# A change to a kernel

A Trainium2 kernel in Tile. Each change is traced through the code before it is run; then its result is given, and at the end why.

## The inputs

From the reference program:

~~~python
D_MODEL = 2048
BATCH = 1
SEQ = 512
DEPTH = 1
DEC_BATCH = 1
DEC_SEQ = 32
PAST_LEN = 128
CHUNK = 64
MEM_LEN = 256
RET_HEADS = 8
RET_HEAD_DIM = 128
RET_WIDTH = RET_HEADS * RET_HEAD_DIM
GMLP_GROUPS = 4
GMLP_GROUP_DIM = 128
GMLP_WIDTH = GMLP_GROUPS * GMLP_GROUP_DIM
GMLP_CHUNK = 128
XA_HEADS = 4
XA_HEAD_DIM = 128
XA_WIDTH = XA_HEADS * XA_HEAD_DIM
MIX_WIDTH = RET_WIDTH + GMLP_WIDTH + XA_WIDTH
IN_WIDTH = 4 * RET_WIDTH + 3 * GMLP_WIDTH + 2 * XA_WIDTH
ROPE_BASE = 10000.0
EPS = 1e-6
kernel_name = "hybrid_retention_gmlp_memxattn_stream_step"
_first_inputs = setup_inputs
_narrow_inputs = setup_inputs
_drawn_inputs = setup_inputs
def setup_inputs(seed: int = 0) -> dict:
    key = jax.random.key(seed)
    ks = jax.random.split(key, 20)
    f32 = jnp.float32
    nrm = lambda k, shape, scale: jax.random.normal(k, shape, f32) * scale
    return {
        "x_prompt": nrm(ks[0], (BATCH, SEQ, D_MODEL), 1.0),
        "x_sample": nrm(ks[1], (DEC_BATCH, DEC_SEQ, D_MODEL), 1.0),
        "mem_prompt": nrm(ks[2], (BATCH, MEM_LEN, D_MODEL), 1.0),
        "state_ret": nrm(ks[3], (DEPTH, DEC_BATCH, RET_HEADS, RET_HEAD_DIM, RET_HEAD_DIM), 0.5),
        "cache_mem_k": nrm(ks[4], (DEPTH, DEC_BATCH, MEM_LEN, XA_HEADS, XA_HEAD_DIM), 1.0),
        "cache_mem_v": nrm(ks[5], (DEPTH, DEC_BATCH, MEM_LEN, XA_HEADS, XA_HEAD_DIM), 1.0),
        "g_norm": 1.0 + nrm(ks[6], (DEPTH, D_MODEL), 0.02),
        "w_in": nrm(ks[7], (DEPTH, D_MODEL, IN_WIDTH), D_MODEL ** -0.5),
        "g_ret": 1.0 + nrm(ks[8], (DEPTH, RET_WIDTH), 0.02),
        "g_gmlp": 1.0 + nrm(ks[9], (DEPTH, GMLP_WIDTH), 0.02),
        "w_s": nrm(ks[10], (DEPTH, GMLP_GROUPS, GMLP_CHUNK, GMLP_CHUNK), GMLP_CHUNK ** -0.5),
        "b_s": 1.0 + nrm(ks[11], (DEPTH, GMLP_GROUPS, GMLP_CHUNK), 0.02),
        "g_mem": 1.0 + nrm(ks[12], (DEPTH, D_MODEL), 0.02),
        "w_mem_kv": nrm(ks[13], (DEPTH, D_MODEL, 2 * XA_WIDTH), D_MODEL ** -0.5),
        "w_out": nrm(ks[14], (DEPTH, MIX_WIDTH, D_MODEL), MIX_WIDTH ** -0.5),
        "g_final": 1.0 + nrm(ks[15], (D_MODEL,), 0.02),
    }
def setup_inputs(seed=0):
    import zlib
    import numpy as np
    out = dict(_first_inputs(seed))
    spreads = {}
    factors = {}
    for name, (base, spread) in spreads.items():
        noise = np.random.default_rng([zlib.crc32(name.encode()), seed]).standard_normal(out[name].shape)
        drawn = base * np.exp(spread * noise) if base else spread * noise
        out[name] = __import__('jax').numpy.asarray(drawn.astype(out[name].dtype))
    for name, factor in factors.items():
        out[name] = (out[name] * factor).astype(out[name].dtype)
    return out
def setup_inputs(seed=0):
    out = dict(_narrow_inputs(seed))
    wider = {'g_ret': 9.13, 'g_gmlp': 3.22, 'b_s': 11.68, 'g_mem': 3.26, 'g_final': 3.09}
    for name, times in wider.items():
        mean = out[name].mean()
        out[name] = (mean + times * (out[name] - mean)).astype(out[name].dtype)
    return out
def setup_inputs(seed=0):
    import zlib
    import numpy as np
    out = dict(_drawn_inputs(seed))
    spreads = {}
    factors = {}
    for name, (base, spread) in spreads.items():
        noise = np.random.default_rng([zlib.crc32(name.encode()), seed]).standard_normal(out[name].shape)
        drawn = base * np.exp(spread * noise) if base else spread * noise
        out[name] = __import__('jax').numpy.asarray(drawn.astype(out[name].dtype))
    for name, factor in factors.items():
        out[name] = (out[name] * factor).astype(out[name].dtype)
    return out
~~~

## The kernel

This version passes the check below. Parts that the changes do not touch are left out, as marked.

~~~python
from contextlib import ExitStack
from itertools import chain, zip_longest
import concourse.bass as bass
import concourse.tile as tile
from concourse import mybir
from concourse._compat import with_exitstack
F32 = mybir.dt.float32
F32R = mybir.dt.float32r
AF = mybir.ActivationFunctionType
ALU = mybir.AluOpType
AX = mybir.AxisListType
P = 128
D = 2048
KT = 16
TP = 512
TS = 32
T = TP + TS
TH = T // 2
RH = 8
GG = 4
XH = 4
MEM = 256
EPS = 1e-6
DH = 128
KS = 8
# ... lines 26 to 28 left out
PAIRS = ([(f"xa{h}", C_AQ + h * P, C_AG + h * P) for h in range(XH)]
# ... lines 30 to 32 left out
NO = 8
CAT = (["xa0", "xa1", "xa2", "xa3", "r4", "r5", "g0", "g2"] + ["r0", "r1", "r2", "r3", "r6", "r7", "g1", "g3"])
ORDER = [n for n, _, _ in PAIRS] + [f"o{i}" for i in range(NO)]
K_ID, K_TRI, K_KA, K_KD, K_KS, K_QD, K_QD2, K_COS, K_SIN, K_ALL = (
    0, 128, 256, 264, 272, 280, 288, 296, 840, 1384)
G_MEM, G_NORM, G_RET, G_FIN, G_ALL = 0, KT, 2 * KT, 2 * KT + RH, 3 * KT + RH
def constant_table():
# ... lines 40 to 48 left out
    t[:64, K_COS:K_COS + T] = np.cos(ang)
    t[64:, K_COS:K_COS + T] = np.cos(ang)
    t[:64, K_SIN:K_SIN + T] = -np.sin(ang)
    t[64:, K_SIN:K_SIN + T] = np.sin(ang)
    g = np.array(GAMMA, np.float64)[None, :]
    s = DH ** -0.5
# ... lines 55 to 57 left out
    t[:, K_KS:K_KS + RH] = s * g ** (TS - 1 - jj)
    t[:, K_QD:K_QD + RH] = g ** (jj + 1)
# ... lines 60 to 62 left out
def step_kernel(ctx: ExitStack, tc: tile.TileContext, a, o):
    nc = tc.nc
    fixed = [True]
    def put(instruction):
        if fixed[0]:
            tc.keep_in_program_order(instruction)
    def copy(out, in_, scale=1.0):
        put(nc.scalar.activation(out=out, in_=in_, func=AF.Copy, scale=scale))
    def tt(out, in0, in1, op):
        put(nc.vector.tensor_tensor(out=out, in0=in0, in1=in1, op=op))
    def stt(out, in0, scalar, in1, op0, op1):
        put(nc.vector.scalar_tensor_tensor(out=out, in0=in0, scalar=scalar, in1=in1, op0=op0, op1=op1))
    def matmul(out, lhsT, rhs, start, stop, **more):
        put(nc.tensor.matmul(out, lhsT=lhsT, rhs=rhs, start=start, stop=stop, **more))
    const = ctx.enter_context(tc.tile_pool(name="const", bufs=1))
    wp = ctx.enter_context(tc.tile_pool(name="wp", bufs=3))
    ap = ctx.enter_context(tc.tile_pool(name="ap", bufs=1))
    dp = ctx.enter_context(tc.tile_pool(name="dp", bufs=1, space=bass.MemoryType.DRAM))
    pmm = ctx.enter_context(tc.tile_pool(name="pmm", bufs=2, space=bass.MemoryType.PSUM))
    psm = ctx.enter_context(tc.tile_pool(name="psm", bufs=2, space=bass.MemoryType.PSUM))
    ct = const.tile([P, K_COS], F32, name="ct")
    gall = const.tile([P, G_ALL], F32, name="gall")
# ... lines 85 to 90 stand in the diff
    cat = [dp.tile([P, 2, KS, TH], F32, name=f"cat{i}") for i in range(2)]
    cats = {b: dp.tile([P, KS, TH], F32, name=f"cat{b}") for b in ("S1", "S2", "S3", "S4")}
    def halves(x):
        return x.rearrange("p (g t) -> p g t", g=2)
    def keep(name, x):
        k = CAT.index(name)
        nc.sync.dma_start(out=cat[k // KS][:, :, k % KS], in_=halves(x))
    def acc(tag, name):
        return pmm.tile([P, 512], F32, tag=tag, name=name)
    def small(name):
        return psm.tile([P, 1024], F32, tag="sm", name=name)
    def tokens(t):
        return P if t < 4 else TS
    def token_tiles(t0, t1):
        return [(t, min(t + P, t1)) for t in range(t0, t1, P)]
    def rsqrt(out, in_, n):
        nc.gpsimd.tensor_tensor(out=out, in0=in_, in1=mhalf[0:n, 0:1].to_broadcast([n, in_.shape[1]]), op=ALU.pow)
    def split(hi, lo, src):
        copy(hi, src)
        tt(lo, src, hi.bitcast(F32), ALU.subtract)
    A = {}
    def new_block(b, name):
        at = "S3" if b == "21" else b
        if b == "S4":
            t = ap.tile([P, 2, KS, TH], F32R, tag="S4", name=f"{name}S4")
            A[b] = [t[:, 0], t[:, 1]]
        else:
            A[b] = [ap.tile([P, KS, TH], F32R, tag=f"{at}{u}", name=f"{name}{b}{u}") for u in "hl"]
        return A[b]
    def raw_weight(name):
        return wp.tile([P, KS, 2, P], F32, tag="raw", name=name, bufs=3)
    def unit(name, shape=None):
        shape = shape or [P, KS, P]
        return (wp.tile(shape, F32R, tag="whi", name=f"h_{name}", bufs=3), wp.tile(shape, F32R, tag="wlo", name=f"l_{name}", bufs=3))
    W = {}
    def load_half(i, half):
# ... lines 127 to 136 stand in the diff
        r1, r2 = w[0], w[1]
        if key == "t2":
            tt(r1[:, :, 0, :], r1[:, :, 1, :], r1[:, :, 0, :], ALU.subtract)
            w["T2"] = wp.tile([P, KS, P], F32, tag="tmp", name=f"{name}T2", bufs=1)
            tt(w["T2"], r2[:, :, 1, :], r1[:, :, 0, :], ALU.subtract)
            return w["T2"]
        if key == "t1":
            tt(r2[:, :, 0, :], r2[:, :, 0, :], w["T2"], ALU.subtract)
            return r1[:, :, 0, :]
        if key == "t3":
            tt(r1[:, :, 1, :], r2[:, :, 1, :], r1[:, :, 1, :], ALU.subtract)
            return r1[:, :, 1, :]
# ... lines 149 to 155 stand in the diff
    def begin():
        if len(begun) < len(units):
            name, key = units[len(begun)]
            load_half(ORDER.index(name), 0)
            load_half(ORDER.index(name), 1)
            src = sources(name, key)
            u = unit(f"{name}{key}")
            copy(u[0], src)
            begun.append((src, u))
    def ahead():
        if done[0] < len(units):
            if done[0] == len(begun):
                begin()
            name, key = units[done[0]]
            src, u = begun[done[0]]
            tt(u[1], src, u[0].bitcast(F32), ALU.subtract)
            W[name][key] = u
            done[0] += 1
            begin()
    def multiply(ps, w, x, start, middle=None):
        for k in range(KS):
            if middle and k == 3:
                middle()
            for j, (ww, xx) in enumerate(((w[0], x[0]), (w[0], x[1]), (w[1], x[0]))):
                matmul(ps[:, 0:TH], lhsT=ww[:, k, :], rhs=xx[:, k, :], start=start and k == 0 and j == 0,
                                 stop=k == KS - 1 and j == 2, skip_group_check=True)
    def product(ps, name, key, b, start, middle=None):
        ahead()
        multiply(ps, W[name][key], A[b], start, middle)
    def part(name):
        return wp.tile([P, TH], F32, tag="part", name=name, bufs=3)
    def project(name, make, other=iter(()), drain=True):
        i = ORDER.index(name)
        load_half(i + 1, 0)
        x0 = make(f"{name}_0")
        y, x = acc("Y", f"{name}y"), acc("X", f"{name}x")
        product(y, name, "11", "11", True)
        u1 = part(f"{name}u1")
        copy(u1, y[:, 0:TH])
        next(other, None)
        product(x, name, "21", "12", True)
        tt(x0[:, 0:TH], u1, x[:, 0:TH], ALU.add)
        next(other, None)
        product(y, name, "t2", "S2", False)
        u2 = part(f"{name}u2")
        copy(u2, y[:, 0:TH])
        next(other, None)
        z = acc("X", f"{name}z")
        product(z, name, "t1", "S1", True)
        p5 = part(f"{name}p5")
        copy(p5, z[:, 0:TH])
        next(other, None)
        product(y, name, "t3", "S3", False)
        x1 = make(f"{name}_1")
        tt(x1[:, TH:T], p5, y[:, 0:TH], ALU.add)
        load_half(i + 1, 1)
        next(other, None)
        product(z, name, "22", "S4", False)
        tt(x1[:, 0:TH], u2, z[:, 0:TH], ALU.add)
        next(other, None)
        product(y, name, "t4", "22", False)
        copy(x0[:, TH:T], y[:, 0:TH])
        if drain:
            for _ in other:
                pass
        return x0, x1
    def together(*parts):
# ... lines 223 to 229 stand in the diff
            matmul(ps[0:t1 - t0, at + i:at + i + 1], lhsT=x[:, t0:t1], rhs=ones[:, 0:1], start=start and i == 0, stop=stop,
                             skip_group_check=True)
    def token_factors(sums, name):
        n, m = sums.shape
        r = const.tile([P, 8], F32, tag="factors", name=name, bufs=2)
        put(nc.vector.tensor_scalar(out=r[0:n, 0:m], in0=sums, scalar1=1.0 / D, scalar2=EPS, op0=ALU.mult, op1=ALU.add))
        rsqrt(r[0:n, 0:m], r[0:n, 0:m], n)
        return r
    def diagonals(r, n, m, pool, name):
        d = pool.tile([n, m, n], F32, name=name)
        tt(d, ident[0:n, 0:n].unsqueeze(1).to_broadcast([n, m, n]), r[0:n, 0:m].unsqueeze(2).to_broadcast([n, m, n]),
           ALU.mult)
        return d
    def to_all_partitions(ps, d):
        n, m, _ = d.shape
        for i in range(0, m, 4):
            k = min(4, m - i)
            matmul(ps[:, i * n:(i + k) * n], lhsT=ones[0:n, :], rhs=d[0:n, i:i + k].rearrange("p i t -> p (i t)"),
                   start=True, stop=True)
# ... lines 249 to 251 left out
    warm = small("warm")
    for _ in range(11):
        matmul(warm[:, 0:P], lhsT=ones, rhs=ones, start=True, stop=True)
    def plain(name, end, between):
        ps = {}
        for j, (k, c, g) in enumerate(((0, 0, 0), (0, 1, 0), (0, 1, 1), (0, 0, 1), (1, 0, 0), (1, 1, 0), (1, 1, 1), (1, 0, 1))):
            if j % 2 == 0:
                ahead()
            if k == 0:
                ps[c, g] = acc("YX"[j % 2], f"{name}p{j}")
            multiply(ps[c, g], W[name][f"{k + 1}{c + 1}"], A[f"{g + 1}{k + 1}"], k == 0)
            if k == 1:
                end(c, g, ps[c, g])
            between(j)
    with tc.tile_pool(name="mkv", bufs=1, reuse_waits="tile") as mkv, ExitStack() as ctx_x:
        mkT_p = mkv.tile([P, XH, MEM], F32, name="mkT_p")
        mv_p = mkv.tile([P, 2, 512], F32, name="mv_p")
        pb = ctx_x.enter_context(tc.tile_pool(name="pb", bufs=1, reuse_waits="tile"))
        with tc.tile_pool(name="pa", bufs=1, reuse_waits="tile") as pa:
# ... lines 271 to 279 stand in the diff
                nc.sync.dma_start(out=xk[k0 // KS][:, :, k0 % KS:k0 % KS + k1 - k0], in_=a["xH"][:, :, k0:k1])
            def load_kv(which, q, pieces=1, tag=None):
                if tag:
                    r = ap.tile([P, 4, 512], F32, tag=tag, name=f"{which}{q}")
                else:
                    r = wp.tile([P, 4, 512], F32, tag="raw", name=f"{which}{q}", bufs=3)
                n = 4 // pieces
                for u in range(0, 4, n):
                    if which == "wk" and q == 0:
                        load_mem(u, u + n)
                    nc.sync.dma_start(out=r[:, u:u + n].rearrange("p k c -> p (k c)"),
                                      in_=a[which][q, :, u * 512:(u + n) * 512])
                return r
            def unit_kv(name, src):
                u = unit(name, [P, 2, 512])
                split(u[0], u[1], src)
                return u
            def halve(x, k):
                while k > 2:
                    k //= 2
                    tt(x[:, 0:k], x[:, 0:k], x[:, k:2 * k], ALU.add)
                s = part("sqm")[:, 0:MEM]
                tt(s, x[:, 0], x[:, 1], ALU.add)
                return s
            xt = {}
# ... lines 305 to 324 stand in the diff
                    u = slice(k, k + 4)
                    split(hi[:, u], lo[:, u], src[:, u])
            mem_tiles = token_tiles(0, MEM)
            wk = [load_kv("wk", 0, 2)]
            load_mem(4, 8)
            wk.append(load_kv("wk", 1))
            load_mem(8, 12)
# ... lines 332 to 353 stand in the diff
                i, ks = u // 4, slice(u % 4 * 2, u % 4 * 2 + 2 * n)
                put(nc.scalar.activation(out=mem[i][:, ks], in_=mem[i][:, ks], func=AF.Square))
            def key_unit(u):
                i, k0 = u // 4, u % 4 * 2
                if u < 8:
                    w, src = unit(f"k{u}", [P, 2, 512]), wk[u // 2][:, u % 2 * 2:u % 2 * 2 + 2]
                    if u:
                        copy(w[0], src)
                    for k in (k0, k0 + 1):
                        copy(mm[i][0][:, k], mem[i][:, k], scale=gm[:, KS * i + k:KS * i + k + 1])
                    if not u:
                        copy(w[0], src)
                    tt(w[1], src, w[0].bitcast(F32), ALU.subtract)
                    for k in (k0, k0 + 1):
                        stt(mm[i][1][:, k], mem[i][:, k], gm[:, KS * i + k:KS * i + k + 1], mm[i][0][:, k].bitcast(F32),
                            ALU.mult, ALU.subtract)
                    ku[u] = w
                if u in (2, 4):
                    square_mem(u - 2, 2)
            vu = {}
            def value_unit(v):
                if v < 8:
                    vu[v] = unit_kv(f"v{v}", wv[v // 2][:, v % 2 * 2:v % 2 * 2 + 2])
            kps = [acc(tag, f"k{h}") for h, tag in enumerate("YXYX")]
            key_unit(0)
            for u in range(8):
                key_unit(u + 1)
# ... lines 381 to 392 stand in the diff
                            matmul(kps[h][:, 0:MEM], lhsT=ku[u][wi][:, k - 2 * u, h * P:(h + 1) * P],
                                   rhs=mm[k // KS][mi][:, k % KS], start=k + j == 0, stop=k == KT - 1 and j == 2)
            vps = small("vps")
            def value(v, part=None):
                for k in range(2 * v, 2 * v + 2) if part is None else (2 * v + part,):
                    for m in range(2):
                        for j, (mi, wi) in enumerate(((0, 0), (0, 1), (1, 0))):
                            matmul(vps[:, m * 512:(m + 1) * 512],
                                   lhsT=mm[k // KS][mi][:, k % KS, m * P:(m + 1) * P], rhs=vu[v][wi][:, k - 2 * v],
# ... lines 402 to 495 stand in the diff
                yield
            sums_left = last_sums()
        with tc.tile_pool(name="px", bufs=1, reuse_waits="tile") as px:
            def attend(h, aq, sg):
                hs = slice(h * P, (h + 1) * P)
                mkT_s = px.tile([P, MEM], F32, tag="mk", name=f"mk{h}")
                nc.sync.dma_start(out=mkT_s, in_=a["ck"][:, h])
                silu2(sg, px.tile([P, T], F32, tag="th", name=f"xth{h}"))
                yield
                pr = px.tile([P, 5, MEM], F32, tag="pr", name=f"pr{h}")
                st = px.tile([P, 3, 5], F32, tag="st", name=f"st{h}", bufs=2)
                for (t0, t1) in ((0, 4), (4, 5)):
                    n = tokens(t0)
                    ps = small(f"sc{h}_{t0}")
                    for t in range(t0, t1):
                        matmul(ps[0:n, (t - t0) * MEM:(t - t0 + 1) * MEM],
                                         lhsT=aq[:, t * P:t * P + n], rhs=mkT_p[:, h] if t < 4 else mkT_s, start=True, stop=True)
                    put(nc.vector.tensor_reduce(
# ... lines 514 to 542 stand in the diff
                    matmul(ps[:, 0:TP], lhsT=mv_p[:, m, hs], rhs=pT[m][:, 0:TP], start=(m == 0), stop=(m == 1))
                for m in range(2):
                    matmul(ps[:, TP:T], lhsT=mv_s[:, m], rhs=pT[m][:, TP:T], start=(m == 0), stop=(m == 1))
                tt(sg, ps[:, 0:T], sg, ALU.mult)
                keep(f"xa{h}", sg)
            other = sums_left
            for h in range(XH):
                other = chain(other, attend(h, *pair))
                if h + 1 < XH:
                    pair = project(f"xa{h + 1}", lambda name: px.tile([P, T], F32, tag="X", name=f"X{name}", bufs=3), other, False)
                    fixed[0] = False
            for _ in other:
                pass
    with tc.tile_pool(name="pr", bufs=1, reuse_waits="tile") as pr_:
        stats = [pr_.tile([P, 5, 8], F32, name=f"stats{i}") for i in range(2)]
        for s_ in stats:
            nc.vector.memset(s_, 1.0)
        def tmp(name):
            return pr_.tile([P, 5, P], F32, tag="tmp", name=name, bufs=3)
        def flat(t):
            return t.rearrange("p t e -> p (t e)")[:, 0:T]
# ... lines 564 to 569 stand in the diff
            copy(sw[64:128], x[0:64])
            tt(x, x, cos, ALU.mult)
            tt(sw, sw, sin, ALU.mult)
            tt(x, x, sw, ALU.add)
        first_k = pr_.tile([P, 5, P], F32, tag="kn", name="kN0")
        first_v = pr_.tile([P, 5, P], F32, tag="v", name="vN0", bufs=2)
        qk_places = [pr_.tile([P, 5, P], F32, name=f"qk_{i}") for i in range(4)]
        vg_places = [pr_.tile([P, 5, P], F32, name=f"vg_{i}") for i in range(3)]
        for x in qk_places + vg_places:
            nc.gpsimd.memset(x[:, 4, TS:P], 0.0)
        kept = {}
        def scores(h, q, k):
# ... lines 582 to 584 left out
            for _ in range(3):
                yield
            ps = small(f"s{h}")
            for t in range(5):
                nc.tensor.matmul(ps[:, t * P:(t + 1) * P], lhsT=k[:, t, :], rhs=q[:, t, :], start=True, stop=True)
            sT = tmp(f"sT{h}")
            stt(sT, ps[:, 0:5 * P].rearrange("p (t i) -> p t i", t=5), ct[:, K_KA + h:K_KA + h + 1],
                tri.unsqueeze(1).to_broadcast([P, 5, P]), ALU.mult, ALU.mult)
            yield
            pk = small(f"pk{h}")
# ... lines 595 to 597 left out
            copy(kN[:, 0:4, :], pk[:, 0:512].rearrange("p (t e) -> p t e", t=4), scale=ct[:, K_KD + h:K_KD + h + 1])
            copy(kN[:, 4, :], pk[:, 512:640], scale=ct[:, K_KS + h:K_KS + h + 1])
            kept[h] = (q, sT, kN)
        def retain(h, x, sg):
            q, sT, kN = kept.pop(h)
            gam = GAMMA[h]
            silu2(flat(sg), flat(tmp(f"th{h}")))
            yield
            pv = small(f"pv{h}")
# ... lines 607 to 613 stand in the diff
                nc.tensor.matmul(pu[:, t * P:(t + 1) * P], lhsT=kN[:, t, :], rhs=v[:, t, :], start=True, stop=True)
            S = pr_.tile([P, 6, P], F32, tag="S", name=f"S{h}")
            nc.sync.dma_start(out=S[:, 4, :], in_=a["state_ret"][h])
            copy(S[:, 0, :], pu[:, 0:P])
            for t in range(1, 4):
                stt(S[:, t, :], S[:, t - 1, :], gam ** P, pu[:, t * P:(t + 1) * P], ALU.mult, ALU.add)
            stt(S[:, 5, :], S[:, 4, :], gam ** TS, pu[:, 512:640], ALU.mult, ALU.add)
# ... lines 621 to 624 left out
            po = small(f"po{h}")
# ... lines 626 to 630 left out
            s_ = stats[h % 2]
            bn = pr_.tile([P, 5, 6], F32, tag="bn", name=f"bn{h}", bufs=2)
            for t in range(5):
                n = tokens(t)
                nc.vector.bn_stats(out=bn[0:n, t, :], in_=po[0:n, t * P:(t + 1) * P])
                nc.vector.bn_aggr(out=s_[0:n, t, 0:2], in_=bn[0:n, t, :])
            nc.vector.tensor_scalar(out=s_[:, :, 2], in0=s_[:, :, 1], scalar1=ct[:, K_QD2 + h:K_QD2 + h + 1],
# ... lines 638 to 645 stand in the diff
                                        scalar2=s_[:, t, 4:5], op0=ALU.subtract, op1=ALU.mult)
            yield
            pt = small(f"pt{h}")
            for t in range(5):
                nc.tensor.transpose(pt[:, t * P:(t + 1) * P], on[:, t, :], ident)
            sg = flat(sg)
            stt(sg, pt[:, 0:T], gret[:, h:h + 1], sg, ALU.mult, ALU.mult)
# ... lines 653 to 661 left out
        gv0 = const.tile([P, 2, T], F32, tag="cs", name="Xgv0")
        gvT = list(project("gv0", lambda name: gv0[:, int(name[-1]), :], other, False))
    with tc.tile_pool(name="pg", bufs=1, reuse_waits="tile") as pg:
# ... lines 665 to 670 left out
        def make(name):
            return pg.tile([P, T], F32, tag="X", name=f"X{name}", bufs=5)
        def cat_sums(k):
            c = pg.tile([P, 2, 2, TH], F32, tag="c", name=f"cats{k}", bufs=2)
# ... lines 675 to 678 left out
            for b, x in zip(("S1", "S2", "S3", "S4"), (b22, b11, b21, b12)):
                nc.sync.dma_start(out=cats[b][:, k], in_=x)
        def sums(b11, b21, b12, b22, out):
            s1, s2, s3, s4 = out
            tt(s1, b21, b22, ALU.add)
            tt(s3, b11, b21, ALU.subtract)
            tt(s2, s1, b11, ALU.subtract)
            tt(s4, b12, s2, ALU.subtract)
# ... lines 687 to 693 left out
        tt(wsT, wsT, tri.unsqueeze(1).to_broadcast([P, GG, P]), ALU.mult)
        def rows_of_v():
            stats = {}
            for t in range(6):
                if t < 5:
                    n = tokens(t)
                    pv = small(f"gv{t}")
                    for g in range(GG):
                        nc.tensor.transpose(pv[0:n, g * P:(g + 1) * P], gvT[g][:, t * P:t * P + n], ident)
# ... lines 703 to 713 stand in the diff
                    tt(gvN[0:n, t - 1, :], gvN[0:n, t - 1, :], gg_bc[0:n], ALU.mult)
                yield
            nc.sync.dma_start(out=o["state_v"], in_=gvN[0:TS, 4, :])
        K7 = KS - 1
        def load_block(b):
            hi, lo = new_block(b, "C")
            src = cats[b] if b in cats else cat[int(b[1]) - 1][:, int(b[0]) - 1]
            nc.sync.dma_start(out=lo[:, 0:K7].bitcast(F32), in_=src[:, 0:K7])
        def split_block(b):
            hi, lo = A[b]
            for u in (slice(0, 4), slice(4, K7)):
                split(hi[:, u], lo[:, u], lo[:, u].bitcast(F32))
        def split_last(b, x):
            split(A[b][0][:, K7], A[b][1][:, K7], x)
        def load(b):
            return lambda: load_block(b)
        def cut(b):
            return lambda: split_block(b)
        def total(k):
            return lambda: cat_sums(k)
# ... lines 734 to 739 stand in the diff
                nc.tensor.matmul(sp[:, t * P:t * P + n], lhsT=gvN[0:n, t, g * P:(g + 1) * P], rhs=wsT[0:n, g, 0:n],
                                 start=True, stop=True)
# ... lines 742 to 751 stand in the diff
                keep(f"g{g}", gate)
            yield
        others = [together(rows_of_v(), in_turn((), (total(2),), (), (total(3),))),
                  in_turn((), (), (total(4),), (), (), (total(5),)),
                  in_turn((), (), (), (total(6),)),
                  in_turn((load("11"),), (load("12"), cut("11")), (load("S2"),), (load("S1"),), (load("21"),),
                          (load("S4"), cut("21")))]
        steps = iter(())
        for g in range(GG):
            gu, gate = project(f"gg{g}", make, together(steps, others[g]))
            steps = gate_steps(g, gu, gate)
        load_block("22")
        split_last("11", gates[2][:, 0:TH])
        split_last("21", gates[2][:, TH:T])
        for _ in steps:
            pass
        zfirst = const.tile([P, 2, 2, TH], F32, tag="cs", name="z0")
        x7 = {f"{g + 1}{i + 1}": gates[2 + i][:, g * TH:(g + 1) * TH] for i in range(2) for g in range(2)}
        nc.sync.dma_start(out=zfirst, in_=a["xH"][:, :, 0:2])
        s7 = pg.tile([P, 4, TH], F32, tag="c", name="s7", bufs=2)
        def between(j):
            if j == 0:
                split_last("12", x7["12"])
                split_block("12")
                load_half(ORDER.index("o1"), 0)
            elif j == 1:
                split_last("22", x7["22"])
                split_block("22")
            elif j == 2:
                load_block("S3")
                sums(x7["11"], x7["21"], x7["12"], x7["22"], [s7[:, i] for i in range(4)])
            elif j == 3:
                split_block("S2")
                split_last("S2", s7[:, 1])
            elif j == 4:
                load_half(ORDER.index("o1"), 1)
            elif j == 5:
# ... lines 789 to 801 left out
    with tc.tile_pool(name="po", bufs=1, reuse_waits="tile") as po_:
        zT = po_.tile([P, 2, KT, TH], F32, name="zT")
        ss = const.tile([P, 2, T], F32, tag="cs", name="ss")
# ... lines 805 to 842 left out
        for fp in range(1, NO):
# ... lines 844 to 848 left out
            def add(c, g, ps):
# ... lines 850 to 949 left out
~~~

## The check

Each version is built for the chip and then run in the instruction-level simulator with its race detector on. The run must end, and the outputs must be finite and agree with the reference within bounds. A version can fail by a data race, a semaphore race, a deadlock, NaN or inf, wrong values, a read of memory that it has not written, or a refusal by the build. The simulator fills memory that was never written with NaN and refuses most reads of bytes that still belong to an earlier tile. Tile gives a tile its slot at its first write; tiles of one tag take their slots in the order in which the code first writes them, while other ready work may be reordered; a deadlock over slots is found when the kernel is built.

## Change 1, to the kernel above

~~~diff
--- before.py
+++ after.py
@@ -85,6 +85,8 @@
     gm, gn = gall[:, G_MEM:G_MEM + KT], gall[:, G_NORM:G_NORM + KT]
     gret, gfin = gall[:, G_RET:G_RET + RH], gall[:, G_FIN:G_FIN + KT]
     mhalf = const.tile([P, 8], F32, name="mhalf")
+    r_bc = const.tile([P, T], F32, name="r_bc")
+    rt = const.tile([P, 4, 5], F32, name="rt")
     ones = const.tile([P, P], F32, name="ones")
     ident = ct[:, K_ID:K_ID + P]
     tri = ct[:, K_TRI:K_TRI + P]
@@ -127,10 +129,7 @@
         if i < len(ORDER):
             w = W.setdefault(ORDER[i], {})
             if half not in w:
-                if i + half == 0:
-                    w[half] = ap.tile([P, KS, 2, P], F32, tag="S3h", name="wxa0_0")
-                else:
-                    w[half] = raw_weight(f"w{ORDER[i]}_{half}")
+                w[half] = raw_weight(f"w{ORDER[i]}_{half}")
                 nc.sync.dma_start(out=w[half].rearrange("p k b c -> p (k b c)"), in_=a["w"][i, half])
     def sources(name, key):
         w = W[name]
@@ -149,7 +148,7 @@
         return {"11": r1[:, :, 0, :], "12": r1[:, :, 1, :], "21": r2[:, :, 0, :], "22": r2[:, :, 1, :],
                 "t4": r2[:, :, 0, :]}[key]
     SEVEN = ("11", "21", "t2", "t1", "t3", "22", "t4")
-    FOUR = {"xa0": (), "o0": ("11", "12", "21", "22"),
+    FOUR = {"xa0": ("11", "12", "21", "22"), "o0": ("11", "12", "21", "22"),
             f"o{NO - 1}": ("11", "21", "t2", "t1", "22", "t3", "t4")}
     units = [(n, key) for n in ORDER for key in FOUR.get(n, SEVEN)]
     begun, done = [], [0]
@@ -223,7 +222,8 @@
         for steps in zip_longest(*parts):
             yield
     def silu2(x, th):
-        put(nc.scalar.activation(out=th, in_=x, func=AF.Tanh, scale=0.5))
+        tt(th, x, r_bc, ALU.mult)
+        put(nc.scalar.activation(out=th, in_=th, func=AF.Tanh, scale=0.5))
         stt(x, th, 1.0, x, ALU.add, ALU.mult)
     def token_sums(ps, at, x, tiles, start, stop):
         for i, (t0, t1) in enumerate(tiles):
@@ -271,9 +271,8 @@
             mem = [ap.tile([P, KS, MEM], F32, tag=f"12{u}", name=f"mem{u}") for u in "hl"]
             mm = [[ap.tile([P, KS, MEM], F32R, tag=f"S{2 - i}{u}", name=f"mm{i}{u}") for u in "hl"] for i in range(2)]
             rm_bc = pa.tile([P, MEM], F32, name="rm_bc")
-            r_bc = pa.tile([P, T], F32, name="r_bc")
             xk = [ap.tile([P, 2, KS, TH], F32, tag="S4", name="x0"), pb.tile([P, 2, KS, TH], F32, name="x1")]
-            ssx = pa.tile([P, 6], F32, name="ssx")
+            ssx = pa.tile([P, 5], F32, name="ssx")
             def load_mem(k0, k1):
                 nc.sync.dma_start(out=mem[k0 // KS][:, k0 % KS:k0 % KS + k1 - k0], in_=a["mem"][:, k0:k1])
             def load_x(k0, k1):
@@ -305,20 +304,13 @@
             def load_tokens(t):
                 n = tokens(t)
                 if t < 4:
-                    xt[t] = ap.tile([P, D], F32, tag=("S3h", "S3l", "11h", "11l")[t], name=f"xt{t}")
-                    nc.sync.dma_start(out=xt[t], in_=a["x"][t * P:t * P + n])
+                    xt[t] = ap.tile([P, D], F32, tag=("S1h", "S1l", "S2h", "S2l")[t], name=f"xt{t}")
                 else:
-                    xt[t] = (wp.tile([TS, D // 2], F32, tag="tmp", name="xt4a", bufs=1),
-                             const.tile([TS, D // 2], F32, tag="cs", name="xt4b"))
-                    for i, x in enumerate(xt[t]):
-                        nc.sync.dma_start(out=x, in_=a["x"][t * P:t * P + n, i * D // 2:(i + 1) * D // 2])
+                    xt[t] = pa.tile([TS, D], F32, name="xt4")
+                nc.sync.dma_start(out=xt[t], in_=a["x"][t * P:t * P + n])
             def square_x(t):
-                if t < 4:
-                    put(nc.scalar.activation(out=xt[t], in_=xt[t], func=AF.Square, accum_out=ssx[:, t:t + 1]))
-                else:
-                    for i, x in enumerate(xt[t]):
-                        put(nc.scalar.activation(out=x, in_=x, func=AF.Square, accum_out=ssx[0:TS, t + i:t + i + 1]))
-                    tt(ssx[0:TS, t:t + 1], ssx[0:TS, t:t + 1], ssx[0:TS, t + 1:t + 2], ALU.add)
+                n = tokens(t)
+                put(nc.scalar.activation(out=xt[t], in_=xt[t], func=AF.Square, accum_out=ssx[0:n, t:t + 1]))
             def block(b, src):
                 hi, lo = new_block(b, "A")
                 for k in range(0, KS, 4):
@@ -332,22 +324,16 @@
             wk.append(load_kv("wk", 2))
             load_mem(12, 16)
             wk.append(load_kv("wk", 3, 1, "22h"))
-            load_tokens(0)
-            load_tokens(1)
-            wv = [load_kv("wv", 0, 1, "22l")]
-            nc.sync.dma_start(out=ct, in_=a["table"][:, 0:K_COS])
-            load_tokens(4)
-            load_tokens(2)
-            wv.append(load_kv("wv", 1))
-            load_tokens(3)
-            wv.append(load_kv("wv", 2))
+            wv = [load_kv("wv", 0, 1, "22l"), load_kv("wv", 1)]
             load_x(0, 4)
             load_x(4, 8)
-            wv.append(load_kv("wv", 3))
+            wv.append(load_kv("wv", 2, 1, "S3h"))
+            load_x(8, 12)
             load_half(0, 0)
-            load_x(8, 12)
+            load_x(12, 16)
+            wv.append(load_kv("wv", 3, 1, "S3l"))
             load_half(0, 1)
-            load_x(12, 16)
+            nc.sync.dma_start(out=ct, in_=a["table"][:, 0:K_COS])
             put(nc.vector.memset(ssx, 1.0))
             ku = {}
             def square_mem(u, n):
@@ -381,12 +367,9 @@
                 if u == 4:
                     part0 = halve(mem[0], KS)
                 elif u == 6:
-                    square_x(0)
                     value_unit(0)
-                    square_x(1)
                 elif u == 7:
                     value_unit(1)
-                    square_x(4)
                 for k in range(2 * u, 2 * u + 2):
                     for h in range(XH):
                         for j, (wi, mi) in enumerate(((0, 0), (1, 0), (0, 1))):
@@ -402,94 +385,91 @@
                                    start=(k == 0 and j == 0), stop=(k == KT - 1 and j == 2))
             def scale_x(i, k0, k1):
                 for k in range(k0, k1):
-                    stt(xk[i][:, :, k], xk[i][:, :, k], gn[:, KS * i + k:KS * i + k + 1], halves(r_bc), ALU.mult, ALU.mult)
-            def split_x(i, k0, k1):
-                if k0 == 0:
-                    new_block(f"1{i + 1}", "A")
-                h = A[f"1{i + 1}"]
-                split(h[0][:, k0:k1], h[1][:, k0:k1], xk[i][:, 0, k0:k1])
+                    copy(xk[i][:, :, k], xk[i][:, :, k], scale=gn[:, KS * i + k:KS * i + k + 1])
+            (h11, h21), (h12, h22) = ((x[:, 0], x[:, 1]) for x in xk)
             value_unit(2)
+            scale_x(0, 0, 4)
             value(0)
-            square_x(2)
             value_unit(3)
+            square_mem(4, 2)
+            scale_x(0, 4, 8)
             value(1)
-            square_x(3)
             value_unit(4)
-            r = token_factors(ssx[:, 0:5], "r")
+            block("11", h11)
             value(2)
-            square_mem(4, 2)
-            d = diagonals(r, P, 5, pa, "r_d")
             value_unit(5)
+            square_mem(6, 2)
+            scale_x(1, 0, 4)
             value(3)
-            value(4, 0)
-            ps = small("r_ps")
-            to_all_partitions(ps, d)
-            copy(r_bc, ps[:, 0:T])
-            value(4, 1)
-            square_mem(6, 2)
-            scale_x(0, 0, 4)
             value_unit(6)
             for h in range(XH):
                 copy(mkT_p[:, h], kps[h][:, 0:MEM])
+            part1 = halve(mem[1], KS)
+            scale_x(1, 4, 8)
+            value(4)
+            value_unit(7)
+            block("12", h12)
             value(5)
-            value_unit(7)
-            scale_x(0, 4, 8)
+            ahead()
             value(6)
-            split_x(0, 0, 4)
-            split_x(0, 4, 8)
+            ahead()
+            block("21", h21)
             value(7)
             first = const.tile([P, 2, T], F32, tag="cs", name="Xxa0")
             pair = first[:, 0, :], first[:, 1, :]
-            (h11, h21), (h12, h22) = ((x[:, 0], x[:, 1]) for x in xk)
-            fps = {}
-            def first_products(i, c, g):
-                if i == 0:
-                    fps[c, g] = acc("YX"[c], f"xa0p{c}{g}")
-                for k in range(KS):
-                    matmul(fps[c, g][:, 0:TH], lhsT=W["xa0"][i][:, k, c, :], rhs=xk[i][:, g, k],
-                           start=i + k == 0, stop=i * k == KS - 1)
-                if i:
-                    copy(pair[c][:, g * TH:(g + 1) * TH], fps[c, g][:, 0:TH])
-            load_half(1, 0)
-            load_half(1, 1)
-            first_products(0, 0, 1)
-            scale_x(1, 0, 4)
-            scale_x(1, 4, 8)
-            first_products(0, 1, 1)
-            block("22", h22)
-            part1 = halve(mem[1], KS)
-            first_products(0, 0, 0)
-            split_x(1, 0, 4)
-            split_x(1, 4, 8)
-            ahead()
-            first_products(0, 1, 0)
-            tt(h11, h11, h21, ALU.subtract)
-            ps = small("rm_ps")
-            token_sums(ps, 512, part0, mem_tiles, True, False)
-            token_sums(ps, 512, part1, mem_tiles, False, True)
-            rm = token_factors(ps[:, 512:514], "rm")
-            tt(h21, h21, h22, ALU.add)
-            d = diagonals(rm, P, 2, pa, "rm_d")
-            ahead()
-            block("S1", h21)
-            first_products(1, 0, 1)
-            for m in range(2):
-                copy(mv_p[:, m], vps[:, m * 512:(m + 1) * 512], scale=rm[:, m:m + 1])
-            first_products(1, 1, 1)
-            to_all_partitions(ps, d)
-            copy(rm_bc, ps[:, 0:MEM])
-            tt(h22, h22, h11, ALU.subtract)
-            for h in range(XH):
-                tt(mkT_p[:, h], mkT_p[:, h], rm_bc, ALU.mult)
-            block("S2", h22)
-            first_products(1, 0, 0)
-            nc.sync.dma_start(out=o["cache_k"], in_=mkT_p)
-            nc.sync.dma_start(out=o["cache_v"].rearrange("(m p) c -> p m c", p=P), in_=mv_p)
-            first_products(1, 1, 0)
+            rs = {}
+            def first_end(c, g, ps):
+                copy(pair[c][:, g * TH:(g + 1) * TH], ps[:, 0:TH])
+            def first_between(j):
+                if j == 0:
+                    load_half(1, 0)
+                    load_half(1, 1)
+                    for t in (0, 1, 2, 3, 4):
+                        load_tokens(t)
+                    block("22", h22)
+                elif j == 1:
+                    tt(h11, h11, h21, ALU.subtract)
+                    rs["ps"] = ps = small("rm_ps")
+                    token_sums(ps, 512, part0, mem_tiles, True, False)
+                    token_sums(ps, 512, part1, mem_tiles, False, True)
+                    rs["rm"] = rm = token_factors(ps[:, 512:514], "rm")
+                    tt(h21, h21, h22, ALU.add)
+                    rs["rm_d"] = diagonals(rm, P, 2, pa, "rm_d")
+                elif j == 2:
+                    to_all_partitions(rs["ps"], rs["rm_d"])
+                    tt(h22, h22, h11, ALU.subtract)
+                    copy(rm_bc, rs["ps"][:, 0:MEM])
+                    for m in range(2):
+                        copy(mv_p[:, m], vps[:, m * 512:(m + 1) * 512], scale=rs["rm"][:, m:m + 1])
+                    for t in range(2):
+                        square_x(t)
+                elif j == 3:
+                    tt(h12, h12, h22, ALU.subtract)
+                    square_x(2)
+                elif j == 4:
+                    square_x(3)
+                    square_x(4)
+                    r = token_factors(ssx, "r")
+                    block("S3", h11)
+                    put(nc.vector.tensor_copy(out=rt[:, 0], in_=r[:, 0:5]))
+                    for i, f in ((1, DH ** -0.5), (2, 0.5)):
+                        put(nc.vector.tensor_scalar(out=rt[:, i], in0=r[:, 0:5], scalar1=f, scalar2=None, op0=ALU.mult))
+                    tt(rt[:, 3], rt[:, 0], rt[:, 0], ALU.mult)
+                    rs["r_d"] = diagonals(r, P, 5, pa, "r_d")
+                elif j == 5:
+                    ps = small("r_ps")
+                    to_all_partitions(ps, rs["r_d"])
+                    copy(r_bc, ps[:, 0:T])
+                    block("S2", h22)
+                elif j == 6:
+                    block("S1", h21)
+                    for h in range(XH):
+                        tt(mkT_p[:, h], mkT_p[:, h], rm_bc, ALU.mult)
+                    nc.sync.dma_start(out=o["cache_k"], in_=mkT_p)
+                    nc.sync.dma_start(out=o["cache_v"].rearrange("(m p) c -> p m c", p=P), in_=mv_p)
+            plain("xa0", first_end, first_between)
             def last_sums():
-                block("S3", h11)
                 yield
-                tt(h12, h12, h22, ALU.subtract)
                 yield
                 block("S4", h12)
                 put(nc.vector.tensor_scalar(out=gret, in0=gret, scalar1=0.5, scalar2=None, op0=ALU.mult))
@@ -514,29 +494,29 @@
                         out=st[0:n, 0, t0:t1],
                         in_=ps[0:n, 0:(t1 - t0) * MEM].rearrange("p (t m) -> p t m", m=MEM),
                         axis=AX.X, op=ALU.max, negate=True))
-                    put(nc.vector.tensor_scalar(out=st[0:n, 0, t0:t1], in0=st[0:n, 0, t0:t1], scalar1=DH ** -0.5,
-                                            scalar2=None, op0=ALU.mult))
+                    tt(st[0:n, 0, t0:t1], st[0:n, 0, t0:t1], rt[0:n, 1, t0:t1], ALU.mult)
                     for t in range(t0, t1):
                         put(nc.scalar.activation(out=pr[0:n, t, :], in_=ps[0:n, (t - t0) * MEM:(t - t0 + 1) * MEM],
-                                             func=AF.Exp, bias=st[0:n, 0, t:t + 1], scale=DH ** -0.5,
+                                             func=AF.Exp, bias=st[0:n, 0, t:t + 1], scale=rt[0:n, 1, t:t + 1],
                                              accum_out=st[0:n, 1, t:t + 1]))
                     put(nc.vector.reciprocal(out=st[0:n, 2, t0:t1], in_=st[0:n, 1, t0:t1]))
-                    put(nc.vector.tensor_scalar(out=st[0:n, 2, t0:t1], in0=st[0:n, 2, t0:t1], scalar1=0.5, scalar2=None,
-                                                op0=ALU.mult))
+                    tt(st[0:n, 2, t0:t1], st[0:n, 2, t0:t1], rt[0:n, 2, t0:t1], ALU.mult)
                     for t in range(t0, t1):
                         copy(pr[0:n, t, :], pr[0:n, t, :], scale=st[0:n, 2, t:t + 1])
                 yield
                 yield
                 mv_s = px.tile([P, 2, P], F32, tag="mk", name=f"mv{h}")
                 nc.sync.dma_start(out=mv_s, in_=a["cv"][:, :, hs])
-                pT = []
+                pT, pss = [], []
                 for m in range(2):
                     ps = small(f"pT_ps{h}_{m}")
                     for t in range(5):
                         n = tokens(t)
                         put(nc.tensor.transpose(ps[:, t * P:t * P + n], pr[0:n, t, m * P:(m + 1) * P], ident[0:n, 0:n]))
-                    pT.append(px.tile([P, T], F32, tag=("pT", "th")[m], name=f"pT{h}{m}"))
-                    copy(pT[m], ps[:, 0:T])
+                    pss.append(ps)
+                for m in range(2):
+                    pT.append(pr.rearrange("p t m -> p (t m)")[:, m * T:(m + 1) * T])
+                    copy(pT[m], pss[m][:, 0:T])
                 yield
                 ps = small(f"ao{h}")
                 for m in range(2):
@@ -564,6 +544,8 @@
         cs = const.tile([P, 2, T], F32, tag="cs", name="cs")
         nc.scalar.dma_start(out=cs, in_=a["table"][:, K_COS:].rearrange("p (u t) -> p u t", u=2))
         cos, sin = cs[:, 0, :], cs[:, 1, :]
+        for x in (cos, sin):
+            tt(x, x, r_bc, ALU.mult)
         def rope(x, name):
             sw = flat(tmp(f"sw_{name}"))
             copy(sw[0:64], x[64:128])
@@ -607,7 +589,8 @@
             for t in range(5):
                 nc.tensor.transpose(pv[:, t * P:(t + 1) * P], x[:, t, :], ident)
             v = pr_.tile([P, 5, P], F32, tag="v", name=f"vN{h}", bufs=2) if h else first_v
-            copy(v, pv[:, 0:5 * P].rearrange("p (t e) -> p t e", t=5))
+            for t in range(5):
+                copy(v[:, t, :], pv[:, t * P:(t + 1) * P], scale=rt[:, 0, t:t + 1])
             yield
             pu = small(f"pu{h}")
             for t in range(5):
@@ -638,8 +621,7 @@
                                     scalar2=EPS, op0=ALU.mult, op1=ALU.add)
             rsqrt(s_[:, :, 3], s_[:, :, 2], P)
             yield
-            nc.vector.tensor_scalar(out=s_[:, :, 4], in0=s_[:, :, 3], scalar1=ct[:, K_QD + h:K_QD + h + 1],
-                                    scalar2=None, op0=ALU.mult)
+            stt(s_[:, :, 4], s_[:, :, 3], ct[:, K_QD + h:K_QD + h + 1], rt[:, 0], ALU.mult, ALU.mult)
             on = tmp(f"on{h}")
             for t in range(5):
                 nc.vector.tensor_scalar(out=on[:, t, :], in0=po[:, t * P:(t + 1) * P], scalar1=s_[:, t, 0:1],
@@ -703,11 +685,13 @@
                     bn = pg.tile([P, 12], F32, tag="bn", name=f"gbn{t}", bufs=2)
                     nc.vector.bn_stats(out=bn[0:n, 0:6], in_=pv[0:n, 0:512])
                     nc.vector.bn_aggr(out=bn[0:n, 6:8], in_=bn[0:n, 0:6])
-                    nc.vector.tensor_scalar(out=bn[0:n, 8:9], in0=bn[0:n, 7:8], scalar1=EPS, scalar2=None, op0=ALU.add)
+                    nc.vector.tensor_scalar(out=bn[0:n, 8:9], in0=bn[0:n, 7:8], scalar1=rt[0:n, 3, t:t + 1], scalar2=EPS,
+                                            op0=ALU.mult, op1=ALU.add)
                     rsqrt(bn[0:n, 9:10], bn[0:n, 8:9], n)
                     stats[t] = pv, bn
                 if t > 0:
                     (pv, bn), n = stats.pop(t - 1), tokens(t - 1)
+                    tt(bn[0:n, 9:10], bn[0:n, 9:10], rt[0:n, 0, t - 1:t], ALU.mult)
                     stt(bn[0:n, 10:11], bn[0:n, 6:7], -1.0, bn[0:n, 9:10], ALU.mult, ALU.mult)
                     nc.scalar.activation(out=gvN[0:n, t - 1, :], in_=pv[0:n, 0:512], func=AF.Identity,
                                          bias=bn[0:n, 10:11], scale=bn[0:n, 9:10])
@@ -734,6 +718,7 @@
         gates = {}
         def gate_steps(g, gu, gate):
             silu2(gate, pg.tile([P, T], F32, tag="th", name=f"gth{g}"))
+            tt(gate, gate, r_bc, ALU.mult)
             sp = small(f"sp{g}")
             for t in range(5):
                 n = tokens(t)
@@ -742,10 +727,11 @@
             yield
             s = pg.tile([P, T], F32, tag="s", name=f"s{g}")
             b = bs_bc[:, g * P:(g + 1) * P]
+            stt(gu, gu, 0.5, r_bc, ALU.mult, ALU.mult)
             tt(s[:, 0:TP].rearrange("p (t i) -> p t i", t=4), sp[:, 0:TP].rearrange("p (t i) -> p t i", t=4),
                b.unsqueeze(1).to_broadcast([P, 4, P]), ALU.add)
             tt(s[:, TP:T], sp[:, TP:T], b[:, 0:TS], ALU.add)
-            stt(gu, gu, 0.5, s, ALU.mult, ALU.mult)
+            tt(gate, gate, s, ALU.mult)
             tt(gate, gu, gate, ALU.mult)
             gates[g] = gate
             if g < 2:
~~~

### Trace

**Step 1. The hunks.**
- const: `r_bc` (2176 B) moves in from `pa`; `rt` [P,4,5] is new.
- `load_half`: wxa0_0 goes to tag `raw` (3 slots).
- `FOUR["xa0"]`: four units for xa0, which now take `whi`/`wlo` slots (3 each).
- `silu2`: multiplies by `r_bc` before tanh.
- `ssx` has 5 columns. xt0..3 go to S1h, S1l, S2h, S2l; xt4 becomes a `pa` tile [32,2048].
- DMA list reordered: wv2 and wv3 in S3h/S3l, token loads moved later.
- Squares of x leave the key loop.
- First phase: x is scaled by `gn` only; `plain("xa0", first_end, first_between)` replaces `first_products`.
- attend: scales from `rt`; `pT` lives inside `pr`; two `sm` tiles at once.
- rope tables, `v`, `s_[:, :, 4]`, GMLP statistics, gate and gu gain factors r.

**Step 2. Is the algebra right?** q and k get r through cos and sin, and v through `rt[:,0,t]`. `silu2` now yields 2·silu(rx)/r. Retention restores r in `s_[:, :, 4]`. Attention restores it through `rt[:,2]` = 0.5r. The gate restores it through `tt(gate, gate, r_bc)`. For gv, var·r²+EPS is used, and then rstd·r is both the scale and a factor of the bias. All of these match the old values. For t = 4, rows 32..127 of r come from `memset(ssx, 1.0)`, so they are finite.

**Step 3. Does `pT` overwrite live `pr`?** The two slices end at 2·544 = 1088 of 1280 elements. The ten transposes into `pss` are all written before the first copy, so their reads precede the overwrite. Two `sm` tiles fit `bufs=2`. Closed.

**Step 4. Are the first-phase tags free?** xt0..3 take the `mm` slots, last read by value(7), which comes before `plain`. Block 21 maps to S3h/S3l, whose wv2 and wv3 end at value_unit(5) and value_unit(7). Block 12 takes the mem slots after both `halve` calls. Block S3 is written after j=4, while block 21 is last read at j=3. Blocks S2 and S1 come after the squares. In `raw`, load_half(1,0) follows wv1, and load_half(1,1) follows xa0's half 0, whose last reader is the second `ahead()`. No trouble there.

**Step 5. Space.** The `pa` peak from printed tiles is const 8640 + wp 56512 + ap 121856 + mkv 8192 + pb 17408 + pa 12832 = 225440 B. In px the loss of tag pT (2176) nearly offsets the 2272 added in const. On the same count px held 227488 B before (if `pb` stays open) and 227584 B now. The po phase also grows by 2272 B, and its tiles are mostly left out. The limit cannot be settled from the print, though nothing printed exceeds 224 KiB = 229376 B.

**Step 6. Do the `whi` slots keep up with `ahead()` inside `plain`?** `units` starts xa0 11, 12, 21, 22, then xa1 11, 21. `ahead()` finishes the lo part of one unit and calls `begin()`, whose `copy(u[0], src)` writes the next unit's hi on ScalarE. Two calls precede `plain`: 11 and 12 are done, and 21 is begun. The second call's hi copy waits for v7's slot, freed by value(7). That needs only earlier ScalarE work, so it resolves.

The order of use, from the tuple (k, c, g), is: j0 11, j1 12, j2 12, j3 11, j4 21, j5 22, j6 22, j7 21. The last reads are therefore 12 at j2, 11 at j3, 22 at j6 and 21 at j7.

**Step 7. First trip, j=0.** `ahead()` begins 22; the holders are 11, 12 and 21. The copy waits for 12, freed by j2's matmuls. On TensorE the work before j2 is j0, j1 and `token_sums`, which needs part0 and part1 from earlier `halve` calls. No cycle, provided a free slot may be taken whichever tile frees it.

**Step 8. Middle trip, j=2.** `ahead()` begins xa1 11; the holders are 11, 21 and 22, so the copy waits for j3. Before j3, TensorE must run `to_all_partitions(rs["ps"], rs["rm_d"])`. `rm_d` comes from VectorE work after block 22's lo part, whose ScalarE hi copy precedes the blocked copy. So `rm_d` arrives, j3 runs, and 11 is freed.

**Step 9. Trip j=4.** Four units are done and five begun. `ahead()` writes the lo of xa1 11, then begins xa1 21. The holders of `whi` are xa0 21 (until j7), xa0 22 (until j6) and xa1 11 (until the next project). All three slots are taken, so the ScalarE copy for xa1 21 cannot start before j6's matmuls finish. After it in ScalarE's program order comes
`square_x(3)`, `square_x(4)` from `elif j == 4`. Then `r = token_factors(ssx, "r")` reads all five columns, and `rs["r_d"] = diagonals(r, ...)` needs r.

Then j=5: multiply, and after it `to_all_partitions(ps, rs["r_d"])` on TensorE. Only after that does j=6 emit its multiply.

The cycle is: hi copy of xa1 21 → needs j6's matmuls → behind the `r_d` matmuls on TensorE → need `r_d` → needs squares 3 and 4 → behind the hi copy on ScalarE.

**Step 10. Can reordering break it?** `copy` and `matmul` pass through `put`, and so does the Square activation. `fixed[0]` is True here; it turns False only after the project of xa1. So ScalarE cannot hoist the squares and TensorE cannot hoist j6. The Trainium skill describes ScalarE as strict FIFO and has matmuls start in program order, so the hardware offers no way round either. The later `plain` of o0 runs with `fixed[0]` False, so it does not show that this order is safe. In `project`, the early hi copy waits only for the multiply right behind its `ahead()`, with no ScalarE-fed matmul between.

**Step 11. Remaining operands.** The `rt` scalars are [n,1] fp32 in SBUF, the added GpSimd-visible operands are SBUF only, and `stt(..., rt[:, 0], ...)` has matching [P,5] shapes. `token_sums` uses bank 1 of `rm_ps` and the broadcast uses bank 0. These places hold.

**Step 12. Weighing.** The values and the tile lifetimes come out right on paper. The slot cycle of step 9 exists for any choice among the three slots, and it is met while the build allocates. The unseen po space is only a possibility. The forecast is a deadlock over the `whi` slots, found at build.

Verdict before the run: it deadlocks (chance of passing: 7 in 100).

### Result

The version deadlocked.

~~~text
DeadlockException: Deadlock detected!
Tile wxa2_1_1046 (needed by I-1047, InstDMACopy from kernel.py::133) is waiting for a slot of tag 'raw' of pool 'wp' (bufs=3); all of that tag's slots are held by wxa1_0_632, wxa1_1_634, wxa2_0_906.
Tile h_xa121_753 (needed by I-755, InstActivation from kernel.py::70) is waiting for a slot of tag 'whi' of pool 'wp' (bufs=3); all of that tag's slots are held by h_xa021_581, h_xa022_604, h_xa111_690.
If the tiles on a line above must be live at the same time, raise bufs= for their tag or give some of them another tag.
  line 928, in kernel: with tile.TileContext(nc) as tc:
~~~

## Trying a fix

Step 9 found this cycle. `h_xa121_753` is its early hi copy, and `h_xa021_581`, `h_xa022_604`, `h_xa111_690` are its three `whi` holders. The `raw` line, with `wxa2_1_1046`, follows from it. Beyond moving the squares, `r_d` must also precede `block("S3", h11)`, whose lo part needs a blocked ScalarE copy.

~~~diff
--- before.py
+++ after.py
@@ -446,10 +446,7 @@
                 elif j == 3:
                     tt(h12, h12, h22, ALU.subtract)
-                    square_x(2)
-                elif j == 4:
-                    square_x(3)
-                    square_x(4)
+                    for t in (2, 3, 4):
+                        square_x(t)
                     r = token_factors(ssx, "r")
-                    block("S3", h11)
                     put(nc.vector.tensor_copy(out=rt[:, 0], in_=r[:, 0:5]))
                     for i, f in ((1, DH ** -0.5), (2, 0.5)):
@@ -457,4 +454,6 @@
                     tt(rt[:, 3], rt[:, 0], rt[:, 0], ALU.mult)
                     rs["r_d"] = diagonals(r, P, 5, pa, "r_d")
+                elif j == 4:
+                    block("S3", h11)
                 elif j == 5:
                     ps = small("r_ps")
~~~

The squares and the whole chain to `r_d` now precede the `ahead()` of j=4 on ScalarE and VectorE. They wait at most for j3's matmuls, so j5's broadcast and j6 can run and free `h_xa022_581`'s neighbour among the holders, the 22 unit. Block S3 still follows the last read of block 21. No tile is added. The remaining risk is a hidden later fault, above all space in the largely unprinted po phase. Chance of passing: 76 in 100.

The patched version passed the check.

The run confirms that the patched version builds and passes; it was not run on a chip. The patch cures the fault and keeps the change. It gives up trip 4's later start for the last squares: VectorE's `ahead()` work there now follows the chain to `r_d`. The forecast's "`h_xa022_581`" is wrong: 581 belongs to `h_xa021`, and unit 22 is `h_xa022_604`. No other printed place shows a need for mending.

## Why change 1 failed

The rule, from the code and the message: with three `whi` slots, and `put` keeping program order while `fixed[0]` is True, a prefetch copy may wait only for a product that needs nothing queued behind that copy.

Before the change, `FOUR["xa0"]` was empty, so xa0 held no `whi` slot, and the squares and `r_bc` came before `first_products`.

On a chip. The build stops while the instructions are being ordered, so no program exists and nothing reaches a chip.

The trace in hindsight. Steps 9 and 10 decided it. The `raw` line was not foreseen.

Step 5's counts hold. With 32 B rounding, const is 8640 B including `r_bc` and `rt`, the `pa` sum is 225440 B, and with `pb` open the px counts are 227488 B before and 227584 B now. None exceeds 229376 B. The printed code closes `pb` only with `ctx_x`, at the end of the block that also holds px, so `pb` is open there.

The patched version has the same pools and tiles, so its pass settles that space fits, the po phase included. It also supports the algebra and tile lifetimes of steps 2 to 4 in the simulator. No second fault showed.

To carry over. When weight units are prefetched through a small tag in kept program order, list for each prefetch copy the last reader of every holder. Then check that no matmul up to and including the freeing one needs work queued behind that copy, whether directly on its engine or through another engine that waits for it.
